# A change to a kernel

A Trainium2 kernel in raw Bass. Each change is traced through the code before it is run; then its result is given, and at the end why.

## The inputs

From the reference program:

~~~python
D_MODEL = 1024
BATCH = 1
SEQ = 256
DEPTH = 2
DEC_BATCH = 8
DEC_SEQ = 1
PAST_LEN = 2048
PAGE_SIZE = 128
N_META = 16
EPS = 1e-6
N_EVEN = (DEPTH + 1) // 2
N_ODD = DEPTH // 2
D_POOL = D_MODEL // 2
POOL_WINDOWS = (2, 4, 8, 16)
N_POOL_GROUPS = len(POOL_WINDOWS)
POOL_GROUP = D_POOL // N_POOL_GROUPS
POOL_BUF = max(POOL_WINDOWS) - 1
D_SSM = D_MODEL - D_POOL
SSM_GROUP = 16
N_SSM_GROUPS = D_SSM // SSM_GROUP
SSM_STATE = 64
D_FF = 2816
GLA_HEADS = 4
GLA_DK = D_MODEL // 2 // GLA_HEADS
GLA_DV = D_MODEL // GLA_HEADS
GLA_KEY = GLA_HEADS * GLA_DK
GLA_VAL = GLA_HEADS * GLA_DV
GLA_GATE_RANK = 16
GLA_GATE_NORM = 16.0
GLA_CHUNK = 64
META_PAD = (-N_META) % GLA_CHUNK
N_EXPERTS = 8
TOP_K = 2
D_EXPERT = 896
kernel_name = "hybrid_pool_s5_gla_moe_step"
~~~

The reference program's inputs, by name, type and shape:

~~~text
x_prompt: float32 [1, 256, 1024]
x_sample: float32 [8, 1, 1024]
state_pool: float32 [1, 8, 15, 512]
state_s5_re: float32 [1, 8, 32, 64]
state_s5_im: float32 [1, 8, 32, 64]
state_gla: float32 [1, 8, 4, 128, 256]
meta_tokens: float32 [16, 1024]
norm_mix_e: float32 [1, 1024]
w_in_e: float32 [1, 1024, 1024]
w_pool: float32 [1, 4, 128, 128]
pool_scale: float32 [1, 512]
s5_a_re: float32 [1, 32, 64]
s5_a_im: float32 [1, 32, 64]
s5_log_dt: float32 [1, 32]
s5_b_re: float32 [1, 32, 64, 16]
s5_b_im: float32 [1, 32, 64, 16]
s5_c_re: float32 [1, 32, 16, 64]
s5_c_im: float32 [1, 32, 16, 64]
s5_d: float32 [1, 512]
w_glu: float32 [1, 512, 512]
b_glu: float32 [1, 512]
w_out_e: float32 [1, 1024, 1024]
norm_ffn_e: float32 [1, 1024]
ffn_w1: float32 [1, 1024, 2816]
ffn_w3: float32 [1, 1024, 2816]
ffn_w2: float32 [1, 2816, 1024]
norm_mix_o: float32 [1, 1024]
w_in_o: float32 [1, 1024, 3072]
w_gk1: float32 [1, 1024, 16]
w_gk2: float32 [1, 16, 512]
b_gk: float32 [1, 512]
gla_norm: float32 [1, 256]
w_out_o: float32 [1, 1024, 1024]
norm_ffn_o: float32 [1, 1024]
w_router: float32 [1, 1024, 8]
moe_w1: float32 [1, 8, 1024, 896]
moe_w3: float32 [1, 8, 1024, 896]
moe_w2: float32 [1, 8, 896, 1024]
norm_final: float32 [1024]
~~~

## The kernel

This version passes the check below. Parts that the changes do not touch are left out, as marked.

~~~python
import math
import concourse.bass as bass
from concourse import mybir
from contextlib import ExitStack
F32 = mybir.dt.float32
U32 = mybir.dt.uint32
ALU = mybir.AluOpType
ACT = mybir.ActivationFunctionType
AX = mybir.AxisListType
P = 128
D = 1024
DC = D // P
NPROMPT = 272
NSAMP = 8
T = NPROMPT + NSAMP
EPS = 1e-6
NG = 4
PAST = 15
ST = 16
FF = 2816
FC = FF // P
H = 4
DV = 256
VC = DV // P
CH = 68
NCH = NPROMPT // CH
SUB = 17
NSUB = CH // SUB
MID = SUB // 2
NE = 8
EC = 896 // P
CAP = 128
EW = EC * P
HW = EW // 2
NRT = 3
RT = -(-T // NRT)
RT0 = [0, RT, T - RT]
UT = 16
UNIT = UT * P
SLOTS = 11
W_IN_E, W_GLU, W_OUT_E = 0, 4, 5
FFN_UP = W_OUT_E + 4
FFN_DOWN = FFN_UP + FC
W_IN_O = FFN_DOWN + FC * DC // UT
W_OUT_O = W_IN_O + 12
MOE = W_OUT_O + 4
DENSE_POOL, DENSE_GLU, DENSE_OUT, DENSE_DOWN, DENSE_IN_O, DENSE_OUT_O, DENSE_MOE = 8, 12, 16, 24, 32, 56, 64
GATED0 = 4
V_NORM = [0, 8, 16, 24, 32]
V_PSCALE, V_D, V_BGLU, V_BGK, V_GNORM = 40, 44, 48, 52, 56
NVEC = 58
C_ID, C_ONE, C_MASK, C_IOTA = 0, 128, 256, 324
C_CNT, C_RESET, C_EPS = C_IOTA + P, C_IOTA + P + 64, C_IOTA + P + 64 + NPROMPT
C_OWN = C_EPS + 1
C_SLOT = C_OWN + NRT
NCST = C_SLOT + 1
TWO_PI = 2 * math.pi
# ... lines 58 to 60 left out
ROUND = 12582912.0
def build(nc, xT_d, vecs_d, cst_d, sel_d, s5p_d, h0_d, bblk_d, cblk_d, past_d, wpool_d, main_d,
# ... lines 63 to 65 left out
    with ctx:
        def sb(name, shape, dt=F32):
            return ctx.enter_context(nc.sbuf_tensor(name, shape, dt))
        def sem(name):
            return ctx.enter_context(nc.semaphore(name))
        ring = sb("ring", [P, SLOTS, UNIT])
        xT = sb("xT", [P, DC, T])
        xn = sb("xn", [P, DC, T])
        sq = sb("sq", [P, DC, T])
        rstd = sb("rstd", [P, T])
        vecs = sb("vecs", [P, NVEC])
# ... lines 77 to 79 left out
        W = 22400
        work = sb("work", [P, W])
        at = [0]
        def region(*shape, rows=P):
            n = int(math.prod(shape))
            v = work[0:rows, at[0]:at[0] + n]
            at[0] += n
            assert at[0] <= W, at[0]
            if len(shape) == 2:
                v = v.rearrange("p (a b) -> p a b", a=shape[0])
            if len(shape) == 3:
                v = v.rearrange("p (a b c) -> p a b c", a=shape[0], b=shape[1])
            return v
        cosT = region(ST, NPROMPT)
        sinT = region(ST, NPROMPT)
        dyn = at[0]
        tabA = region(ST, P)
        tabB = region(ST, P)
        at[0] = dyn
        rotA = region(2, NPROMPT)
        rotB = region(2, NPROMPT)
        scanned = region(2, 2, NPROMPT)
        backC = region(2, 2, NPROMPT)
        backS = region(2, 2, NPROMPT)
        sig = backC.rearrange("p a b c -> p (a b c)")[:, 0:2 * T].rearrange("p (a b) -> p a b", a=2)
        cblk = region(2, ST, 32)
        cf = region(3, ST, 32)
        bblk = region(4, 2, P)
        ycat = region(DC, T)
        upad = region(NG, 16 + NPROMPT)
        z = upad.rearrange("p a b -> p (a b)")[:, 0:4 * T].rearrange("p (a b) -> p a b", a=4)
        pbuf = region(NG, NSAMP * 16).rearrange("p g (b t) -> p g b t", b=NSAMP)
        h0 = region(2, ST, NSAMP)
        buS = region(2, ST, NSAMP)
        hS = region(2, ST, NSAMP)
        par = region(20, ST)
        s5p = region(3, ST)
        wpool = region(NG, P)
        glast = region(2, ST)
        nhi = region(ST, NSAMP)
        at[0] = 0
        hF = region(FC, T)
        silF = region(3, T)
        at[0] = 0
        qT = region(H, T)
        kT = region(H, T)
# ... lines 126 to 128 left out
        bT = region(H, NPROMPT)
        mark = at[0]
        qd = region(H, NPROMPT)
        kd = [region(H, NCH * SUB * (i + 1)) for i in range(NSUB)]
        samp1 = work[:, mark:mark + 2 * H * DV].rearrange("p (a b c) -> p a b c", a=2, b=H)
        gl = work[:, mark:mark + H * T].rearrange("p (a b) -> p a b", a=H)
        qe = region(H, NPROMPT)
        ke = region(H, NPROMPT)
# ... lines 137 to 139 left out
        S = region(H, DV)
        samp0 = region(2, H, DV)
        samp = [samp0, samp1]
        vblk_at = at[0]
        vblk = region(2, 2 * DV, rows=NSAMP)
        ktokS = region(H * P, rows=NSAMP)
        vtokS = region(H * DV, rows=NSAMP)
        egS = region(H, NSAMP)
        gk1 = region(DC, 16)
        gk2 = work[0:16, vblk_at:vblk_at + H * P]
        low = work[0:16, mark:mark + T]
        rms = gx
        assert at[0] <= W - 560 - DC * NE, at[0]
        at[0] = W - 560 - DC * NE
        assert at[0] >= 0
        router = region(DC, NE)
        oT = xn
        vtok = [sq[0:CH, 0:4, :].rearrange("p a b -> p (a b)")[:, 0:H * DV],
                sq[0:CH, 4:8, :].rearrange("p a b -> p (a b)")[:, 0:H * DV]]
        oG = vT
        at[0] = 0
        xtok = region(NRT, D, rows=RT)
        selT = region(NE, T)
        pick = region(NRT, CAP, rows=RT)
        xg = region(DC, CAP)
        silG = region(2, HW)
# ... lines 166 to 179 left out
        base = region(2, rows=1)
        assert at[0] <= W - 560 - DC * NE, at[0]
        at[0] = W - 560
        rt = region(16, NRT * NE, rows=RT)
        rsc = region(8, NRT, rows=RT)
        rtile = [rt[:, n].rearrange("p (t e) -> p t e", t=NRT) for n in range(16)]
        lg, pr, mx8, ix, gates, oh2, taken, postok, gover = rtile[:9]
        idx = sb("idx", [RT, NRT * 8], U32)
        more = sb("more", [1, 1], mybir.dt.int32)
        ringf = ring[:, :, :].rearrange("p s n -> p (s n)")
        up_slot = [ringf[:, k * 2 * EW:(k + 1) * 2 * EW] for k in range(DC)]
        down_slot = [ringf[:, DC * 2 * EW + f * D:DC * 2 * EW + (f + 1) * D] for f in range(EC)]
        banks = [ctx.enter_context(nc.psum_tensor(f"bank{i}", [P, 512], F32)) for i in range(2)]
        pairs = [ctx.enter_context(nc.psum_tensor(f"pair{i}", [P, 2, 512], F32)) for i in range(3)]
        slot_full = [sem(f"slot_full{s}") for s in range(SLOTS)]
        units_used = sem("units_used")
        x_loaded, s5_loaded, late_loaded = sem("x_loaded"), sem("s5_loaded"), sem("late_loaded")
        cst_loaded = sem("cst_loaded")
        l1_loaded = sem("l1_loaded")
        sel_loaded = sem("sel_loaded")
        x_ready = sem("x_ready")
        sq_ready, ss_ready, std_ready, xn_ready = (sem(n) for n in ("sq_ready", "ss_ready", "std_ready", "xn_ready"))
        dve_link, act_link, pool_link = sem("dve_link"), sem("act_link"), sem("pool_link")
        dense_done = sem("dense_done")
        u_copied = sem("u_copied")
        s5_dt, s5_arg, s5_trig, s5_tab = sem("s5_dt"), sem("s5_arg"), sem("s5_trig"), sem("s5_tab")
        bu_done, bu_rot = sem("bu_done"), sem("bu_rot")
        scan_done, back_done, y_done, y_out = sem("scan_done"), sem("back_done"), sem("y_done"), sem("y_out")
        hs_ready, ys_done = sem("hs_ready"), sem("ys_done")
        d_ready, pool_out = sem("d_ready"), sem("pool_out")
        z_ready, sig_ready, gated = sem("z_ready"), sem("sig_ready"), sem("gated")
        up_done, sil_done = sem("up_done"), sem("sil_done")
        states_out, pool_states = sem("states_out"), sem("pool_states")
        s5_folded, yp_out = sem("s5_folded"), sem("yp_out")
        s5_states = sem("s5_states")
        low_done, low_copied, gk_done, gx_ready, gl_ready, b_ready = (
            sem(n) for n in ("low_done", "low_copied", "gk_done", "gx_ready", "gl_ready", "b_ready"))
        q_copied = sem("q_copied")
        dec_arg, dec_exp, dec_ready = sem("dec_arg"), sem("dec_exp"), sem("dec_ready")
# ... lines 219 to 244 left out
        def unit_end(n):
            if n < W_GLU:
                return dense_done, 2 * (n + 1)
            if n == W_GLU:
                return dense_done, DENSE_GLU + 4
            if n < FFN_UP:
                return dense_done, DENSE_OUT + 2 * (n - W_OUT_E + 1)
            if n < FFN_DOWN:
                return up_done, n - FFN_UP + 1
            if n < W_IN_O:
                return dense_done, DENSE_DOWN + -(-UT * (n - FFN_DOWN + 1) // FC)
            if n < W_OUT_O:
                return dense_done, DENSE_IN_O + 2 * (n - W_IN_O + 1)
            return dense_done, DENSE_OUT_O + 2 * (n - W_OUT_O + 1)
        def back(i, length):
            return 3 if i >= 3 else i + length - max(x for x in range(length) if x % 3 == i)
        def bc(ap, shape):
            return ap.broadcast_to(shape)
        def tokens(ap, h=None):
            return ap[:, :, 0:NPROMPT]
        block = ctx.enter_context(nc.Block())
        @block.sync
        def _(sp):
            for n in range(MOE):
                if n >= SLOTS:
                    sp.wait_ge(*unit_end(n - SLOTS))
                sp.dma_start(ring[:, n % SLOTS, :], main_d[n, :, :]).then_inc(slot_full[n % SLOTS], 16)
            def load_up(e, k, done):
                sp.dma_start(up_slot[k], up_d[bass.ds(e * DC + k, 1), :, :].rearrange("o p n -> p (o n)")
                             ).then_inc(done, 16)
            def load_down(e, f, done):
                sp.dma_start(down_slot[f], down_d[bass.ds(e * EC + f, 1), :, :].rearrange("o p n -> p (o n)")
                             ).then_inc(done, 16)
            def wait_main(slot):
                first, last = slot
                sp.wait_ge(*unit_end(max(n for n in range(MOE) if first // UNIT <= n % SLOTS <= (last - 1) // UNIT)))
            for k in range(DC):
                wait_main((k * 2 * EW, (k + 1) * 2 * EW))
                load_up(0, k, up_full[k])
            for f in range(EC):
                wait_main((DC * 2 * EW + f * D, DC * 2 * EW + (f + 1) * D))
                load_down(0, f, down_full[f])
            with sp.Fori(1, NE) as e:
                for k in range(DC):
                    sp.wait_ge(up_used, DC * e + (k + 1 - DC))
                    load_up(e, k, up_full[k])
                for f in range(EC):
                    sp.wait_ge(down_used, EC * e + (f + 1 - EC))
                    load_down(e, f, down_full[f])
            sp.wait_ge(more_ready, 1)
            flag = sp.value_load(more[0:1, 0:1], min_val=0, max_val=1)
            with sp.If(flag):
                def load_all(e):
                    for k in range(DC):
                        load_up(e, k, fb_full)
                    for f in range(EC):
                        load_down(e, f, fb_full)
                sp.wait_ge(fb_gbc, NE)
                load_all(0)
                with sp.Fori(1, NE) as e:
                    sp.wait_ge(fb_down, DC * e)
                    load_all(e)
        @block.gpsimd
        def _(pool):
            for j in range(ST):
                pool.wait_ge(scan_done, j + 1)
                if j >= 2:
                    pool.wait_ge(y_done, j - 1)
                g = scanned[:, j % 2]
                nc.gpsimd.tensor_tensor(backC[:, j % 2], g, bc(cosT[:, j:j + 1, :], [P, 2, NPROMPT]), ALU.mult)
                nc.gpsimd.tensor_tensor(backS[:, j % 2], g, bc(sinT[:, j:j + 1, :], [P, 2, NPROMPT]),
                                        ALU.mult).then_inc(back_done, 1)
            pool.wait_ge(s5_states, 1)
            pool.dma_start(s5p_out, glast).then_inc(states_out, 16)
            pool.wait_ge(hs_ready, 1)
            pool.dma_start(s5s_out, hS).then_inc(states_out, 16)
            pool.wait_ge(str_copied, 3)
            for n in range(NSAMP // 2 * H):
                b, h = 2 * (n // H), n % H
                if n >= 2:
                    pool.wait_ge(outer_done, n - 1)
                nc.gpsimd.tensor_tensor(vblk[:, n % 2].rearrange("p (b v) -> p b v", b=2),
                                        bc(vtokS[:, h * DV:(h + 1) * DV].unsqueeze(1), [NSAMP, 2, DV]),
                                        bc(cst[0:NSAMP, C_ID + b:C_ID + b + 2].unsqueeze(2), [NSAMP, 2, DV]),
                                        ALU.mult).then_inc(vblk_ready, 1)
            pool.wait_ge(S_ready, H * NCH)
            pool.dma_start(glap_d, S).then_inc(states_out, 16)
            pool.wait_ge(states_out, 3 * 16)
        @block.scalar
        def _(act):
            links = [0]
            def link(ins):
                links[0] += 1
                ins.then_inc(act_link, 1)
                act.wait_ge(act_link, links[0])
            act.dma_start(xT[:, :, :], xT_d).then_inc(x_loaded, 16)
            act.dma_start(cst[:, :], cst_d).then_inc(cst_loaded, 16)
            act.dma_start(vecs[:, :], vecs_d).then_inc(cst_loaded, 16)
            act.dma_start(s5p, s5p_d).then_inc(s5_loaded, 16)
            act.dma_start(cblk, cblk_d).then_inc(late_loaded, 16)
            act.dma_start(bblk, bblk_d).then_inc(late_loaded, 16)
            act.dma_start(h0, h0_d).then_inc(late_loaded, 16)
            act.dma_start(pbuf[:, :, :, 0:PAST], past_d).then_inc(late_loaded, 16)
            act.dma_start(wpool, wpool_d).then_inc(late_loaded, 16)
            def squares(i, k):
                if i:
                    act.wait_ge(x_ready, 8 * (i - 1) + k + 1)
                nc.scalar.activation(sq[:, k, :], xT[:, k, :], ACT.Square).then_inc(sq_ready, 1)
            def std(i):
                act.wait_ge(ss_ready, i + 1)
                nc.scalar.activation(rstd[:, :], pairs[2][:, 1, 0:T], ACT.Sqrt, scale=1.0 / D,
                                     bias=cst[:, C_EPS:C_EPS + 1]).then_inc(std_ready, 1)
            act.wait_ge(s5_loaded, 16)
            nc.scalar.activation(par[:, 0], s5p[:, 2], ACT.Exp).then_inc(s5_dt, 1)
            act.wait_ge(x_loaded, 16)
            for k in range(DC):
                squares(0, k)
            act.wait_ge(s5_arg, 1)
            nc.scalar.activation(par[:, 3], par[:, 1], ACT.Exp)
            nc.scalar.activation(par[:, 4], par[:, 2], ACT.Sin)
            nc.scalar.activation(par[:, 5], par[:, 6], ACT.Sin).then_inc(s5_trig, 1)
            act.wait_ge(cst_loaded, 2 * 16)
            std(0)
            def copy_u(o):
                act.wait_ge(dense_done, o + 1)
                if o < 4:
                    nc.scalar.copy(ycat[:, 4 + o, :], banks[o % 2][:, 0:T]).then_inc(u_copied, 1)
                else:
                    g = o - 4
                    act.wait_ge(late_loaded, 5 * 16)
                    nc.scalar.copy(upad[:, g, 16:], banks[o % 2][:, 0:NPROMPT])
                    nc.scalar.copy(pbuf[:, g, :, PAST], banks[o % 2][:, NPROMPT:T]).then_inc(u_copied, 1)
# ... lines 377 to 424 left out
            DB = DENSE_IN_O
# ... lines 426 to 463 left out
            def load_pair(p):
                act.dma_start(samp[p % 2], sgla_d[:, 2 * p:2 * p + 2]).then_inc(samp_loaded[p % 2], 16)
# ... lines 466 to 479 left out
            for k in range(DC):
                nc.scalar.activation(sq[:, k, :], oT[:, k, :], ACT.Square).then_inc(osq_ready, 1)
            for h in range(H):
                act.wait_ge(oss_done, h + 1)
# ... lines 484 to 500 left out
            def copy_tokens(e):
                for u in range(2):
                    act.wait_ge(gath_done, 2 * e + (u + 1))
                    nc.scalar.copy(xg[:, 4 * u:4 * u + 4, :],
                                   banks[u][:, :].rearrange("p (a b) -> p a b", a=4)).then_inc(xg_copied, 1)
            def silu_and_transposes(e):
                act.wait_ge(up_used, DC * e + DC)
                nc.scalar.activation(silG, pairs[0][:, :, 0:HW], ACT.Silu).then_inc(silg_done, 1)
                for u in range(2):
                    n = 4 if u == 0 else EC - 4
                    act.wait_ge(tr_done, 2 * e + (u + 1))
                    nc.scalar.copy(hG[:, 4 * u:4 * u + n, :],
                                   banks[u][:, 0:n * CAP].rearrange("p (a b) -> p a b", a=n)).then_inc(hT_copied, 1)
            def copy_output(e):
                act.wait_ge(down_used, EC * e + EC)
                for u in range(2):
                    nc.scalar.copy(yS[:, u * 512:(u + 1) * 512], pairs[2][:, u, :]).then_inc(y_copied, 1)
# ... lines 518 to 540 left out
            for k in range(DC):
                act.wait_ge(x_ready, 8 * (3 + NE) + k + 1 - 8 + 0)
                nc.scalar.activation(sq[:, k, :], xT[:, k, :], ACT.Square).then_inc(sq_ready, 1)
            std(4)
            for k in range(DC):
                act.wait_ge(xn_ready, 8 * 4 + k + 1)
                act.dma_start(yT_d[:, k, :], xn[:, k, :]).then_inc(y_saved, 16)
            for s in (0, 1):
                act.wait_ge(samp_saved[s], 16 * NSAMP // 4)
# ... lines 550 to 552 left out
        def _(dve):
            links = [0]
            def link(ins):
                links[0] += 1
                ins.then_inc(dve_link, 1)
                dve.wait_ge(dve_link, links[0])
            v = nc.vector
            scr = sq[:, :, :].rearrange("p a b -> p (a b)")
            def normalize(i):
                dve.wait_ge(std_ready, i + 1)
                link(v.reciprocal(rstd[:, :], rstd[:, :]))
                for k in range(DC):
                    w = V_NORM[i] + k
                    v.scalar_tensor_tensor(xn[:, k, :], xT[:, k, :], vecs[:, w:w + 1], rstd[:, :],
                                           ALU.mult, ALU.mult).then_inc(xn_ready, 1)
            def residual(first):
                for m in range(DC):
                    dve.wait_ge(dense_done, first + m + 1)
                    v.tensor_tensor(xT[:, m, :], xT[:, m, :], banks[m % 2][:, 0:T], ALU.add).then_inc(x_ready, 1)
            (dt, ardt, ang, mag, sn, cs, carg, lbr, lbi, fr, fi, pc, ps, t0, t1, t2, t3, t4) = (
                par[:, n] for n in range(18))
            are, aim = s5p[:, 0], s5p[:, 1]
            dve.wait_ge(s5_loaded, 16)
            dve.wait_ge(s5_dt, 1)
            v.tensor_tensor(ardt, are, dt, ALU.mult)
            link(v.tensor_tensor(ang, aim, dt, ALU.mult))
            link(v.tensor_scalar(t0, ang, 1.0 / TWO_PI, ROUND, ALU.mult, ALU.add))
            link(v.tensor_scalar(t0, t0, -ROUND, None, ALU.add))
            for part in (PI_1, PI_2, PI_3):
                link(v.scalar_tensor_tensor(ang, t0, -part, ang, ALU.mult, ALU.add))
            link(v.tensor_scalar(ang, ang, math.pi - 1e-6, -math.pi + 1e-6, ALU.min, ALU.max))
            link(v.scalar_tensor_tensor(t1, ang, -1.0, ang, ALU.mult, ALU.max))
            v.tensor_scalar(carg, t1, -1.0, math.pi / 2, ALU.mult, ALU.add).then_inc(s5_arg, 1)
            v.memset(upad[:, :, 0:16], 0.0)
            dve.wait_ge(cst_loaded, 2 * 16)
            normalize(0)
            dve.wait_ge(s5_trig, 1)
            v.tensor_tensor(lbr, mag, cs, ALU.mult)
            v.tensor_tensor(lbi, mag, sn, ALU.mult)
            v.tensor_tensor(t1, are, are, ALU.mult)
            link(v.tensor_tensor(t2, aim, aim, ALU.mult))
            link(v.tensor_tensor(t1, t1, t2, ALU.add))
            link(v.reciprocal(t1, t1))
            link(v.tensor_scalar(t0, lbr, -1.0, None, ALU.add))
            v.tensor_tensor(fr, t0, are, ALU.mult)
            v.tensor_tensor(t3, lbi, aim, ALU.mult)
            v.tensor_tensor(fi, lbi, are, ALU.mult)
            link(v.tensor_tensor(t4, t0, aim, ALU.mult))
            v.tensor_tensor(fr, fr, t3, ALU.add)
            link(v.tensor_tensor(fi, fi, t4, ALU.subtract))
            v.tensor_tensor(fr, fr, t1, ALU.mult)
            v.tensor_tensor(fi, fi, t1, ALU.mult)
            v.memset(cosT[:, :, 0:1], 1.0)
            v.memset(sinT[:, :, 0:1], 0.0)
            v.tensor_copy(pc, cs)
            link(v.tensor_copy(ps, sn))
            n = 1
            while n < NPROMPT:
                m = min(n, NPROMPT - n)
                c0, s0 = cosT[:, :, 0:m], sinT[:, :, 0:m]
                c1, s1 = cosT[:, :, n:n + m], sinT[:, :, n:n + m]
                A, B = tabA[:, :, 0:m], tabB[:, :, 0:m]
                pcb, psb = bc(pc.unsqueeze(2), [P, ST, m]), bc(ps.unsqueeze(2), [P, ST, m])
                v.tensor_tensor(A, c0, pcb, ALU.mult)
                link(v.tensor_tensor(B, s0, psb, ALU.mult))
                link(v.tensor_tensor(c1, A, B, ALU.subtract))
                v.tensor_tensor(A, c0, psb, ALU.mult)
                link(v.tensor_tensor(B, s0, pcb, ALU.mult))
                v.tensor_tensor(s1, A, B, ALU.add)
                v.tensor_tensor(t0, pc, pc, ALU.mult)
                v.tensor_tensor(t2, ps, ps, ALU.mult)
                link(v.tensor_tensor(t3, pc, ps, ALU.mult))
                v.tensor_tensor(pc, t0, t2, ALU.subtract)
                link(v.tensor_tensor(ps, t3, t3, ALU.add))
                n *= 2
            dve.wait_ge(late_loaded, 5 * 16)
            cr, ci = cblk[:, 0], cblk[:, 1]
            frb, fib = bc(fr.unsqueeze(2), [P, ST, 32]), bc(fi.unsqueeze(2), [P, ST, 32])
            w0 = scr[:, 0:512].rearrange("p (a b) -> p a b", a=ST)
            w1 = scr[:, 512:1024].rearrange("p (a b) -> p a b", a=ST)
            v.tensor_tensor(w0, cr, frb, ALU.mult)
            link(v.tensor_tensor(w1, ci, fib, ALU.mult))
            v.tensor_tensor(cf[:, 0], w0, w1, ALU.subtract)
            link(v.tensor_tensor(cf[:, 1], w1, w0, ALU.subtract))
            v.tensor_tensor(w0, cr, fib, ALU.mult)
            link(v.tensor_tensor(w1, ci, frb, ALU.mult))
            link(v.tensor_tensor(w0, w0, w1, ALU.add))
            v.tensor_scalar(cf[:, 2], w0, -1.0, None, ALU.mult).then_inc(s5_folded, 1)
            def windows():
                dve.wait_ge(u_copied, 8)
                cnt = cst[:, C_CNT:C_CNT + 64].rearrange("p (g t) -> p g t", g=NG)
                L = 16 + NPROMPT
                cur = upad
                bufs = [scr[:, 0:4 * L].rearrange("p (g t) -> p g t", g=4),
                        scr[:, 4 * L:7 * L].rearrange("p (g t) -> p g t", g=3)]
                for g in range(NG):
                    w = 1 << g
                    new = bufs[0][:, g:4, :] if g % 2 == 0 else bufs[1][:, g - 1:3, :]
                    old = cur[:, 1:, :] if g else upad
                    s0 = 2 * w - 1
                    link(v.tensor_tensor(new[:, :, s0:], old[:, :, s0:], old[:, :, s0 - w:L - w], ALU.add))
                    link(v.tensor_scalar(ycat[:, g, 0:NPROMPT], new[:, 0, 16:], 1.0 / (2 * w), None, ALU.mult))
                    link(v.tensor_tensor(ycat[:, g, 0:16], new[:, 0, 16:32], cnt[:, g, :], ALU.mult))
                    link(v.tensor_tensor(ycat[:, g, 0:NPROMPT], ycat[:, g, 0:NPROMPT], upad[:, g, 16:],
                                         ALU.subtract))
                    link(v.tensor_reduce(t4[:, 0:NSAMP], pbuf[:, g, :, 16 - 2 * w:], AX.X, ALU.add))
                    v.scalar_tensor_tensor(ycat[:, g, NPROMPT:T], t4[:, 0:NSAMP], 1.0 / (2 * w), pbuf[:, g, :, PAST],
                                           ALU.mult, ALU.subtract).then_inc(d_ready, 1)
                    cur = new
            def skip(c):
                dve.wait_ge(y_done, 4 * c + 4)
                if c == 0:
                    dve.wait_ge(pool_states, 2 * 16)
                v.scalar_tensor_tensor(z[:, c, 0:NPROMPT], ycat[:, 4 + c, 0:NPROMPT], vecs[:, V_D + c:V_D + c + 1],
                                       pairs[2][:, c % 2, 0:NPROMPT], ALU.mult, ALU.add).then_inc(yp_out, 1)
            for j in range(ST):
                dve.wait_ge(bu_done, j + 1)
                src = pairs[j % 2][:, :, 0:NPROMPT]
                v.tensor_copy(buS[:, :, j, :], pairs[j % 2][:, :, NPROMPT:T])
                v.tensor_tensor(rotA, src, bc(cosT[:, j:j + 1, :], [P, 2, NPROMPT]), ALU.mult)
                ins = v.tensor_tensor(rotB, src, bc(sinT[:, j:j + 1, :], [P, 2, NPROMPT]), ALU.mult)
                ins.then_inc(bu_rot, 1)
                dve.wait_ge(bu_rot, j + 1)
                v.tensor_tensor(rotA[:, 0], rotA[:, 0], rotB[:, 1], ALU.add)
                link(v.tensor_tensor(rotA[:, 1], rotA[:, 1], rotB[:, 0], ALU.subtract))
                if j >= 2:
                    dve.wait_ge(back_done, j - 1)
                g = scanned[:, j % 2]
                m = bc(mag[:, j:j + 1], [P, NPROMPT])
                v.tensor_tensor_scan(g[:, 0], m, rotA[:, 0], 0.0, ALU.mult, ALU.add)
                v.tensor_tensor_scan(g[:, 1], m, rotA[:, 1], 0.0, ALU.mult, ALU.add).then_inc(scan_done, 1)
                dve.wait_ge(scan_done, j + 1)
                v.tensor_copy(glast[:, :, j:j + 1], g[:, :, NPROMPT - 1:])
                if j == 6:
                    windows()
                if j % 4 == 3 and j >= 7:
                    skip(j // 4 - 1)
            skip(3)
            shp = [P, ST, NSAMP]
            q = [scr[:, 128 * n:128 * n + 128].rearrange("p (a b) -> p a b", a=ST) for n in range(8)]
            def wide(a):
                return bc(a.unsqueeze(2), shp)
            v.tensor_tensor(q[0], h0[:, 0], wide(lbr), ALU.mult)
            v.tensor_tensor(q[1], h0[:, 1], wide(lbi), ALU.mult)
            v.tensor_tensor(q[2], buS[:, 0], wide(fr), ALU.mult)
            v.tensor_tensor(q[3], buS[:, 1], wide(fi), ALU.mult)
            v.tensor_tensor(q[4], h0[:, 1], wide(lbr), ALU.mult)
            v.tensor_tensor(q[5], h0[:, 0], wide(lbi), ALU.mult)
            v.tensor_tensor(q[6], buS[:, 1], wide(fr), ALU.mult)
            link(v.tensor_tensor(q[7], buS[:, 0], wide(fi), ALU.mult))
            v.tensor_tensor(q[0], q[0], q[1], ALU.subtract)
            v.tensor_tensor(q[2], q[2], q[3], ALU.subtract)
            v.tensor_tensor(q[4], q[4], q[5], ALU.add)
            link(v.tensor_tensor(q[6], q[6], q[7], ALU.add))
            v.tensor_tensor(hS[:, 0], q[0], q[2], ALU.add)
            link(v.tensor_tensor(hS[:, 1], q[4], q[6], ALU.add))
            v.tensor_scalar(nhi, hS[:, 1], -1.0, None, ALU.mult).then_inc(hs_ready, 1)
            cL, sL = cosT[:, :, NPROMPT - 1], sinT[:, :, NPROMPT - 1]
            def times(a, b):
                v.tensor_tensor(t0, glast[:, 0], a, ALU.mult)
                v.tensor_tensor(t1, glast[:, 1], b, ALU.mult)
                v.tensor_tensor(t2, glast[:, 0], b, ALU.mult)
                link(v.tensor_tensor(t3, glast[:, 1], a, ALU.mult))
                v.tensor_tensor(glast[:, 0], t0, t1, ALU.subtract)
                return v.tensor_tensor(glast[:, 1], t2, t3, ALU.add)
            link(times(cL, sL))
            times(fr, fi).then_inc(s5_states, 1)
# ... lines 720 to 737 left out
            dve.wait_ge(gl_ready, 1)
            link(v.scalar_tensor_tensor(gx, gx, 0.0, gl, ALU.min, ALU.subtract))
            link(v.tensor_scalar(gx, gx, 1.0 / 16.0, None, ALU.mult))
            for h in range(H):
# ... lines 742 to 746 left out
            HN = H * NCH
            v.tensor_tensor(qd.rearrange("p h (n s) -> p (h n) s", s=SUB), b_sub,
                            bc(b_sub[:, :, MID:MID + 1], [P, HN * NSUB, SUB]), ALU.subtract).then_inc(dec_arg, 1)
            for i in range(NSUB):
                w = SUB * (i + 1)
                r = SUB * i + MID
                v.tensor_tensor(kd[i].rearrange("p h (n s) -> p (h n) s", s=w), bc(b_ch[:, :, r:r + 1], [P, HN, w]),
                                b_ch[:, :, 0:w], ALU.subtract).then_inc(dec_arg, 1)
            v.tensor_tensor(ke.rearrange("p h (n s) -> p (h n) s", s=CH), bc(b_ch[:, :, CH - 1:CH], [P, HN, CH]),
                            b_ch, ALU.subtract).then_inc(dec_arg, 1)
            v.tensor_copy(elast.rearrange("p h n -> p (h n)").unsqueeze(2), b_ch[:, :, CH - 1:CH]).then_inc(dec_arg, 1)
            k4 = kT[:, :, 0:NPROMPT].rearrange("p h (n s) -> p h n s", s=CH)
            dve.wait_ge(q_copied, 8)
# ... lines 760 to 817 left out
            normalize(3)
            shp = [RT, NRT, NE]
            mx, sm, den = (rsc[:, n] for n in range(3))
            iota = bc(cst[0:RT, C_IOTA:C_IOTA + NE].unsqueeze(1), shp)
            own = bc(cst[0:RT, C_OWN:C_OWN + NRT].unsqueeze(2), shp)
            for b in (0, 1):
                dve.wait_ge(samp_saved[b], 16 * NSAMP // 4)
            dve.wait_ge(states_out, 3 * 16)
            v.memset(onesT, 1.0)
            dve.wait_ge(logit_done, 1)
            lp = banks[0][0:RT, 0:NRT * NE].rearrange("p (t e) -> p t e", t=NRT)
            link(v.tensor_reduce(mx, lp, AX.X, ALU.max))
            v.tensor_tensor(lg, lp, bc(mx.unsqueeze(2), shp), ALU.subtract).then_inc(shifted, 1)
            dve.wait_ge(exped, 1)
            link(v.tensor_reduce(sm, lg, AX.X, ALU.add))
            link(v.reciprocal(sm, sm))
            link(v.tensor_tensor(pr, lg, bc(sm.unsqueeze(2), shp), ALU.mult))
            for t in range(NRT):
                link(v.max(mx8[:, t, :], pr[:, t, :]))
                link(v.max_index(idx[:, t * 8:(t + 1) * 8], mx8[:, t, :], pr[:, t, :]))
            link(v.tensor_copy(ix.rearrange("p t e -> p (t e)"), idx[:, :]))
            v.tensor_tensor(gates, iota, bc(ix[:, :, 0:1], shp), ALU.is_equal)
            link(v.tensor_tensor(oh2, iota, bc(ix[:, :, 1:2], shp), ALU.is_equal))
            v.tensor_tensor(taken, gates, oh2, ALU.add).then_inc(taken_ready, 1)
            link(v.tensor_tensor(den, mx8[:, :, 0], mx8[:, :, 1], ALU.add))
            link(v.reciprocal(den, den))
            v.tensor_tensor(gates, gates, bc(mx8[:, :, 0:1], shp), ALU.mult)
            link(v.tensor_tensor(oh2, oh2, bc(mx8[:, :, 1:2], shp), ALU.mult))
            link(v.tensor_tensor(gates, gates, oh2, ALU.add))
            link(v.tensor_tensor(gates, gates, bc(den.unsqueeze(2), shp), ALU.mult))
            dve.wait_ge(mtr_done, 1)
            link(v.tensor_copy(mT, banks[1][0:NE, 0:T]))
# ... lines 850 to 852 left out
            dve.wait_ge(ptr_done, 1)
            link(v.tensor_scalar(postok, banks[0][0:RT, 0:NRT * NE].rearrange("p (t e) -> p t e", t=NRT),
                                 1.0, None, ALU.add))
            link(v.tensor_tensor(postok, postok, own, ALU.mult))
            link(v.tensor_scalar(postok, postok, -1.0, None, ALU.add))
            link(v.tensor_reduce(top, banks[0][0:1, 64:64 + NE], AX.X, ALU.max))
            link(v.tensor_scalar(top, top, float(CAP), None, ALU.is_gt))
            v.tensor_copy(more[0:1, 0:1], top).then_inc(more_ready, 1)
            link(v.tensor_scalar(gover, postok, float(CAP), None, ALU.is_ge))
            link(v.tensor_tensor(gover, gover, gates, ALU.mult))
            def make_pick(e):
                v.tensor_tensor(pick, bc(cst[0:RT, C_IOTA:C_IOTA + CAP].unsqueeze(1), [RT, NRT, CAP]),
                                bc(postok[:, :, bass.ds(e, 1)], [RT, NRT, CAP]), ALU.is_equal).then_inc(pick_ready, 1)
            def copy_gates(e):
                dve.wait_ge(gate_done, e + 1)
                v.tensor_copy(gslot, pairs[2][:, 0, 0:1]).then_inc(gate_copied, 1)
            def hidden(e):
                dve.wait_ge(gate_copied, e + 1)
                dve.wait_ge(silg_done, e + 1)
                v.scalar_tensor_tensor(hs, pairs[1][:, :, 0:HW], gslot[:, 0:1], silG, ALU.mult, ALU.mult
                                       ).then_inc(hs_ready2, 1)
            def add_output(e):
                for m in range(DC):
                    dve.wait_ge(sc_done, DC * e + (m + 1))
                    v.tensor_tensor(xT[:, m, :], xT[:, m, :], banks[m % 2][:, 0:T], ALU.add).then_inc(x_ready, 1)
# ... lines 878 to 913 left out
        def _(pe):
            mm = nc.tensor.matmul
            def slot(n):
                return ring[:, n % SLOTS, :].rearrange("p (t m) -> p t m", m=P)
            def unit_loaded(n):
                pe.wait_ge(slot_full[n % SLOTS], 16 * (n // SLOTS + 1))
# ... lines 920 to 934 left out
            def dense(d, unit, tile, kc, rhs, ready=None):
                bank_free(d)
                for k in range(kc):
                    n = unit + (tile + k) // UT
                    if k == 0 or (tile + k) % UT == 0:
                        unit_loaded(n)
                    if ready is not None:
                        pe.wait_ge(ready[0], ready[1] + k + 1)
                    last = mm(banks[d % 2][:, 0:T], slot(n)[:, (tile + k) % UT, :], rhs[:, k, :],
                              start=(k == 0), stop=(k == kc - 1))
                last.then_inc(dense_done, 1)
            def sum_squares(i):
                for k in range(DC):
                    pe.wait_ge(sq_ready, DC * i + k + 1)
                    last = mm(pairs[2][:, 1, 0:T], ones, sq[:, k, :], start=(k == 0), stop=(k == DC - 1))
                last.then_inc(ss_ready, 1)
            pe.wait_ge(cst_loaded, 2 * 16)
            sum_squares(0)
            def project_in(o):
                dense(o, W_IN_E, DC * o, DC, xn, (xn_ready, 0) if o == 0 else None)
# ... lines 955 to 957 left out
            def y_tile(j):
                c, r = j // 4, 32 * (j % 4)
                if j == 0:
                    pe.wait_ge(s5_folded, 1)
                if j % 4 == 0 and c >= 2:
                    pe.wait_ge(yp_out, c - 1)
                pe.wait_ge(back_done, j + 1)
                out = pairs[2][r:r + 32, c % 2, 0:NPROMPT]
                mm(out, cf[:, 0, j, :], backC[:, j % 2, 0], start=True, stop=False)
                mm(out, cf[:, 1, j, :], backS[:, j % 2, 1], start=False, stop=False)
                mm(out, cf[:, 2, j, :], backS[:, j % 2, 0], start=False, stop=False)
                mm(out, cf[:, 2, j, :], backC[:, j % 2, 1], start=False, stop=True).then_inc(y_done, 1)
            for j in range(ST):
# ... lines 971 to 973 left out
                if j >= 2:
                    pe.wait_ge(bu_rot, j - 1)
                for x in range(2):
                    last = mm(pairs[j % 2][:, x, 0:T], bblk[r:r + 32, c, x, :], ycat[r:r + 32, 4 + c, :],
                              start=True, stop=True)
                last.then_inc(bu_done, 1)
                if j < 6:
                    project_in(2 + j)
# ... lines 982 to 1122 left out
            for t in range(NRT):
# ... lines 1124 to 1128 left out
                last.then_inc(xtr_done, 1)
            def expert_rows(src):
                for t in (NRT - 1, *range(NRT - 1)):
                    last = nc.tensor.transpose(banks[1][0:NE, RT0[t]:RT0[t] + RT], src[:, t, :],
                                               cst[0:RT, C_ID:C_ID + RT])
                return last
# ... lines 1135 to 1147 left out
            def gather(e):
                pe.wait_ge(pick_ready, e + 1)
                for t in range(NRT):
                    last = mm(pairs[2][:, 0, 0:1], pick[:, t, :], gates[:, t, bass.ds(e, 1)],
                              start=(t == 0), stop=(t == NRT - 1))
                last.then_inc(gate_done, 1)
                for k in range(DC):
                    for t in range(NRT):
                        last = mm(banks[k // 4][:, (k % 4) * CAP:(k % 4 + 1) * CAP], xtok[:, t, k * P:(k + 1) * P],
                                  pick[:, t, :], start=(t == 0), stop=(t == NRT - 1))
                    if k % 4 == 3:
                        last.then_inc(gath_done, 1)
            def up(e):
                for k in range(DC):
                    if k % 4 == 0:
                        pe.wait_ge(xg_copied, 2 * e + (k // 4 + 1))
                    pe.wait_ge(up_full[k], 16 * e + 16)
                    for x in range(2):
                        for u in range(2):
                            last = mm(pairs[x][:, u, 0:HW], xg[:, k, :],
                                      up_slot[k][:, x * EW + u * HW:x * EW + (u + 1) * HW],
                                      start=(k == 0), stop=(k == DC - 1))
                    last.then_inc(up_used, 1)
            def scatter(e):
                pe.wait_ge(y_copied, 2 * e + 2)
                for m in range(DC):
                    if m >= 2:
                        pe.wait_ge(x_ready, DC * e + (3 * DC + m - 1))
                    mm(banks[m % 2][:, 0:T], yS[:, m * P:(m + 1) * P],
                       selT[:, bass.ds(e, 1), :].rearrange("p a b -> p (a b)"), start=True, stop=True
                       ).then_inc(sc_done, 1)
            def transposes(e):
                pe.wait_ge(hs_ready2, e + 1)
                for f in range(EC):
                    h = hs.rearrange("p a b -> p (a b)")[:, f * P:(f + 1) * P]
                    last = nc.tensor.transpose(banks[f // 4][:, (f % 4) * CAP:(f % 4 + 1) * CAP], h, ident)
                    if f in (3, EC - 1):
                        last.then_inc(tr_done, 1)
            def down(e):
                pe.wait_ge(hT_copied, 2 * e + 2)
                for f in range(EC):
                    pe.wait_ge(down_full[f], 16 * e + 16)
                    for u in range(2):
                        last = mm(pairs[2][:, u, :], hG[:, f, :], down_slot[f][:, u * 512:(u + 1) * 512],
                                  start=(f == 0), stop=(f == EC - 1))
                    last.then_inc(down_used, 1)
            pe.wait_ge(selT_ready, NE)
            pe.wait_ge(xtr_copied, NRT)
            gather(0)
            up(0)
# ... lines 1198 to 1247 left out
def kernel(**inputs):
# ... lines 1249 to 1254 left out
    def features(x):
        return x.reshape(x.shape[0], -1, P).transpose(2, 1, 0)
    def tiles(w):
        K, M = w.shape
        return w.reshape(K // P, P, M // P, P).transpose(2, 0, 1, 3)
    def units(t, n):
        t = t.reshape(-1, n, P, P)
        return t.transpose(0, 2, 1, 3).reshape(t.shape[0], P, n * P)
    x = np.concatenate([a["meta_tokens"], a["x_prompt"][0], a["x_sample"][:, 0]], axis=0)
    ins = {"xT": features(x)}
# ... lines 1265 to 1284 left out
    def states(s):
        s = s.reshape(s.shape[:-2] + (ST, P))
        return np.moveaxis(np.moveaxis(s, -1, 0), -1, 1)
    G = 2 * ST
# ... lines 1289 to 1319 left out
    for name, v in ins.items():
        v = np.ascontiguousarray(v)
        arrays["in_" + name] = v
        args.append(nc.dram_tensor("in_" + name, v.shape, mb.dt.from_np(v.dtype), kind="ExternalInput").ap())
    for name, shape in outs:
        args.append(nc.dram_tensor("out_" + name, shape, mb.dt.float32, kind="ExternalOutput").ap())
# ... lines 1326 to 1331 left out
    s5p = o["s5prompt"].transpose(1, 2, 0).reshape(2, 1, 1, G, 64)
# ... lines 1333 to 1338 left out
~~~

## The check

Each version is built for the chip and then run in the instruction-level simulator with its race detector on. The run must end, and the outputs must be finite and agree with the reference within bounds. A version can fail by a data race, a semaphore race, a deadlock, NaN or inf, wrong values, a read of memory that it has not written, or a refusal by the build. The simulator fills memory that was never written with NaN and refuses most reads of bytes that still belong to an earlier tile.

## Change 1, to the kernel above

~~~diff
--- before.py
+++ after.py
@@ -35,6 +35,7 @@
 NRT = 3
 RT = -(-T // NRT)
 RT0 = [0, RT, T - RT]
+TDVE = 9
 UT = 16
 UNIT = UT * P
 SLOTS = 11
@@ -96,8 +97,8 @@
         tabA = region(ST, P)
         tabB = region(ST, P)
         at[0] = dyn
-        rotA = region(2, NPROMPT)
-        rotB = region(2, NPROMPT)
+        rotA = region(2, 2, NPROMPT)
+        rotB = sq[:, :, :].rearrange("p a b -> p (a b)")[:, 0:4 * NPROMPT].rearrange("p (j x t) -> p j x t", j=2, x=2)
         scanned = region(2, 2, NPROMPT)
         backC = region(2, 2, NPROMPT)
         backS = region(2, 2, NPROMPT)
@@ -202,8 +203,8 @@
         dve_link, act_link, pool_link = sem("dve_link"), sem("act_link"), sem("pool_link")
         dense_done = sem("dense_done")
         u_copied = sem("u_copied")
-        s5_dt, s5_arg, s5_trig, s5_tab = sem("s5_dt"), sem("s5_arg"), sem("s5_trig"), sem("s5_tab")
-        bu_done, bu_rot = sem("bu_done"), sem("bu_rot")
+        s5_dt, s5_arg, s5_trig, s5_pow = sem("s5_dt"), sem("s5_arg"), sem("s5_trig"), sem("s5_pow")
+        bu_done, bu_rot, rot_ready = sem("bu_done"), sem("bu_rot"), sem("rot_ready")
         scan_done, back_done, y_done, y_out = sem("scan_done"), sem("back_done"), sem("y_done"), sem("y_out")
         hs_ready, ys_done = sem("hs_ready"), sem("ys_done")
         d_ready, pool_out = sem("d_ready"), sem("pool_out")
@@ -262,9 +263,37 @@
             return ap.broadcast_to(shape)
         def tokens(ap, h=None):
             return ap[:, :, 0:NPROMPT]
+        NLINK = 1 + 4 * math.ceil(math.log2(NPROMPT))
+        def rotation_tables(eng, link, lo, hi):
+            cT, sT = cosT[:, lo:hi], sinT[:, lo:hi]
+            pc, ps, t0, t2, t3 = (par[:, n, lo:hi] for n in (11, 12, 13, 15, 16))
+            eng.memset(cT[:, :, 0:1], 1.0)
+            link(eng.memset(sT[:, :, 0:1], 0.0))
+            n = 1
+            while n < NPROMPT:
+                m = min(n, NPROMPT - n)
+                c0, s0 = cT[:, :, 0:m], sT[:, :, 0:m]
+                A, B = tabA[:, lo:hi, 0:m], tabB[:, lo:hi, 0:m]
+                shp = [P, hi - lo, m]
+                pcb, psb = pc.unsqueeze(2).broadcast_to(shp), ps.unsqueeze(2).broadcast_to(shp)
+                eng.tensor_tensor(A, c0, pcb, ALU.mult)
+                eng.tensor_tensor(t0, pc, pc, ALU.mult)
+                eng.tensor_tensor(t2, ps, ps, ALU.mult)
+                eng.tensor_tensor(t3, pc, ps, ALU.mult)
+                link(eng.tensor_tensor(B, s0, psb, ALU.mult))
+                link(eng.tensor_tensor(cT[:, :, n:n + m], A, B, ALU.subtract))
+                eng.tensor_tensor(A, c0, psb, ALU.mult)
+                link(eng.tensor_tensor(B, s0, pcb, ALU.mult))
+                eng.tensor_tensor(pc, t0, t2, ALU.subtract)
+                eng.tensor_tensor(ps, t3, t3, ALU.add)
+                link(eng.tensor_tensor(sT[:, :, n:n + m], A, B, ALU.add))
+                n *= 2
         block = ctx.enter_context(nc.Block())
         @block.sync
         def _(sp):
+            sp.wait_ge(s5_loaded, 16)
+            sp.wait_ge(cst_loaded, 2 * 16)
+            sp.wait_ge(x_loaded, 16)
             for n in range(MOE):
                 if n >= SLOTS:
                     sp.wait_ge(*unit_end(n - SLOTS))
@@ -306,6 +335,13 @@
                     load_all(e)
         @block.gpsimd
         def _(pool):
+            links = [0]
+            def link(ins):
+                links[0] += 1
+                ins.then_inc(pool_link, 1)
+                pool.wait_ge(pool_link, links[0])
+            pool.wait_ge(s5_pow, 1)
+            rotation_tables(nc.gpsimd, link, TDVE, ST)
             for j in range(ST):
                 pool.wait_ge(scan_done, j + 1)
                 if j >= 2:
@@ -337,10 +373,10 @@
                 links[0] += 1
                 ins.then_inc(act_link, 1)
                 act.wait_ge(act_link, links[0])
+            act.dma_start(s5p, s5p_d).then_inc(s5_loaded, 16)
             act.dma_start(xT[:, :, :], xT_d).then_inc(x_loaded, 16)
             act.dma_start(cst[:, :], cst_d).then_inc(cst_loaded, 16)
             act.dma_start(vecs[:, :], vecs_d).then_inc(cst_loaded, 16)
-            act.dma_start(s5p, s5p_d).then_inc(s5_loaded, 16)
             act.dma_start(cblk, cblk_d).then_inc(late_loaded, 16)
             act.dma_start(bblk, bblk_d).then_inc(late_loaded, 16)
             act.dma_start(h0, h0_d).then_inc(late_loaded, 16)
@@ -602,29 +638,10 @@
             link(v.tensor_tensor(fi, fi, t4, ALU.subtract))
             v.tensor_tensor(fr, fr, t1, ALU.mult)
             v.tensor_tensor(fi, fi, t1, ALU.mult)
-            v.memset(cosT[:, :, 0:1], 1.0)
-            v.memset(sinT[:, :, 0:1], 0.0)
-            v.tensor_copy(pc, cs)
-            link(v.tensor_copy(ps, sn))
-            n = 1
-            while n < NPROMPT:
-                m = min(n, NPROMPT - n)
-                c0, s0 = cosT[:, :, 0:m], sinT[:, :, 0:m]
-                c1, s1 = cosT[:, :, n:n + m], sinT[:, :, n:n + m]
-                A, B = tabA[:, :, 0:m], tabB[:, :, 0:m]
-                pcb, psb = bc(pc.unsqueeze(2), [P, ST, m]), bc(ps.unsqueeze(2), [P, ST, m])
-                v.tensor_tensor(A, c0, pcb, ALU.mult)
-                link(v.tensor_tensor(B, s0, psb, ALU.mult))
-                link(v.tensor_tensor(c1, A, B, ALU.subtract))
-                v.tensor_tensor(A, c0, psb, ALU.mult)
-                link(v.tensor_tensor(B, s0, pcb, ALU.mult))
-                v.tensor_tensor(s1, A, B, ALU.add)
-                v.tensor_tensor(t0, pc, pc, ALU.mult)
-                v.tensor_tensor(t2, ps, ps, ALU.mult)
-                link(v.tensor_tensor(t3, pc, ps, ALU.mult))
-                v.tensor_tensor(pc, t0, t2, ALU.subtract)
-                link(v.tensor_tensor(ps, t3, t3, ALU.add))
-                n *= 2
+            link(v.tensor_copy(pc, cs))
+            v.tensor_copy(ps, sn).then_inc(s5_pow, 1)
+            dve.wait_ge(s5_pow, 1)
+            rotation_tables(nc.vector, link, 0, TDVE)
             dve.wait_ge(late_loaded, 5 * 16)
             cr, ci = cblk[:, 0], cblk[:, 1]
             frb, fib = bc(fr.unsqueeze(2), [P, ST, 32]), bc(fi.unsqueeze(2), [P, ST, 32])
@@ -638,13 +655,14 @@
             link(v.tensor_tensor(w1, ci, frb, ALU.mult))
             link(v.tensor_tensor(w0, w0, w1, ALU.add))
             v.tensor_scalar(cf[:, 2], w0, -1.0, None, ALU.mult).then_inc(s5_folded, 1)
+            dve.wait_ge(s5_folded, 1)
             def windows():
                 dve.wait_ge(u_copied, 8)
                 cnt = cst[:, C_CNT:C_CNT + 64].rearrange("p (g t) -> p g t", g=NG)
                 L = 16 + NPROMPT
                 cur = upad
-                bufs = [scr[:, 0:4 * L].rearrange("p (g t) -> p g t", g=4),
-                        scr[:, 4 * L:7 * L].rearrange("p (g t) -> p g t", g=3)]
+                bufs = [xn[:, :, :].rearrange("p a b -> p (a b)")[:, 0:4 * L].rearrange("p (g t) -> p g t", g=4),
+                        scr[:, 4 * NPROMPT:4 * NPROMPT + 3 * L].rearrange("p (g t) -> p g t", g=3)]
                 for g in range(NG):
                     w = 1 << g
                     new = bufs[0][:, g:4, :] if g % 2 == 0 else bufs[1][:, g - 1:3, :]
@@ -665,28 +683,40 @@
                     dve.wait_ge(pool_states, 2 * 16)
                 v.scalar_tensor_tensor(z[:, c, 0:NPROMPT], ycat[:, 4 + c, 0:NPROMPT], vecs[:, V_D + c:V_D + c + 1],
                                        pairs[2][:, c % 2, 0:NPROMPT], ALU.mult, ALU.add).then_inc(yp_out, 1)
+            def scan(j):
+                if j >= 2:
+                    dve.wait_ge(back_done, j - 1)
+                dve.wait_ge(rot_ready, j + 1)
+                g = scanned[:, j % 2]
+                m = bc(mag[:, j:j + 1], [P, NPROMPT])
+                v.tensor_tensor_scan(g[:, 0], m, rotA[:, j % 2, 0], 0.0, ALU.mult, ALU.add)
+                v.tensor_tensor_scan(g[:, 1], m, rotA[:, j % 2, 1], 0.0, ALU.mult, ALU.add).then_inc(scan_done, 1)
+            def last_state(j):
+                dve.wait_ge(scan_done, j + 1)
+                v.tensor_copy(glast[:, :, j:j + 1], scanned[:, j % 2, :, NPROMPT - 1:])
             for j in range(ST):
+                if j == TDVE:
+                    dve.wait_ge(pool_link, NLINK)
                 dve.wait_ge(bu_done, j + 1)
                 src = pairs[j % 2][:, :, 0:NPROMPT]
+                A, B = rotA[:, j % 2], rotB[:, j % 2]
                 v.tensor_copy(buS[:, :, j, :], pairs[j % 2][:, :, NPROMPT:T])
-                v.tensor_tensor(rotA, src, bc(cosT[:, j:j + 1, :], [P, 2, NPROMPT]), ALU.mult)
-                ins = v.tensor_tensor(rotB, src, bc(sinT[:, j:j + 1, :], [P, 2, NPROMPT]), ALU.mult)
-                ins.then_inc(bu_rot, 1)
+                v.tensor_tensor(A, src, bc(cosT[:, j:j + 1, :], [P, 2, NPROMPT]), ALU.mult)
+                v.tensor_tensor(B, src, bc(sinT[:, j:j + 1, :], [P, 2, NPROMPT]), ALU.mult).then_inc(bu_rot, 1)
+                if j:
+                    scan(j - 1)
                 dve.wait_ge(bu_rot, j + 1)
-                v.tensor_tensor(rotA[:, 0], rotA[:, 0], rotB[:, 1], ALU.add)
-                link(v.tensor_tensor(rotA[:, 1], rotA[:, 1], rotB[:, 0], ALU.subtract))
-                if j >= 2:
-                    dve.wait_ge(back_done, j - 1)
-                g = scanned[:, j % 2]
-                m = bc(mag[:, j:j + 1], [P, NPROMPT])
-                v.tensor_tensor_scan(g[:, 0], m, rotA[:, 0], 0.0, ALU.mult, ALU.add)
-                v.tensor_tensor_scan(g[:, 1], m, rotA[:, 1], 0.0, ALU.mult, ALU.add).then_inc(scan_done, 1)
-                dve.wait_ge(scan_done, j + 1)
-                v.tensor_copy(glast[:, :, j:j + 1], g[:, :, NPROMPT - 1:])
+                v.tensor_tensor(A[:, 0], A[:, 0], B[:, 1], ALU.add)
+                v.tensor_tensor(A[:, 1], A[:, 1], B[:, 0], ALU.subtract).then_inc(rot_ready, 1)
+                if j:
+                    last_state(j - 1)
                 if j == 6:
                     windows()
-                if j % 4 == 3 and j >= 7:
-                    skip(j // 4 - 1)
+                if j % 4 == 0 and j >= 8:
+                    skip(j // 4 - 2)
+            scan(ST - 1)
+            last_state(ST - 1)
+            skip(2)
             skip(3)
             shp = [P, ST, NSAMP]
             q = [scr[:, 128 * n:128 * n + 128].rearrange("p (a b) -> p a b", a=ST) for n in range(8)]
@@ -833,8 +863,11 @@
             link(v.reciprocal(sm, sm))
             link(v.tensor_tensor(pr, lg, bc(sm.unsqueeze(2), shp), ALU.mult))
             for t in range(NRT):
-                link(v.max(mx8[:, t, :], pr[:, t, :]))
-                link(v.max_index(idx[:, t * 8:(t + 1) * 8], mx8[:, t, :], pr[:, t, :]))
+                last = v.max(mx8[:, t, :], pr[:, t, :])
+            link(last)
+            for t in range(NRT):
+                last = v.max_index(idx[:, t * 8:(t + 1) * 8], mx8[:, t, :], pr[:, t, :])
+            link(last)
             link(v.tensor_copy(ix.rearrange("p t e -> p (t e)"), idx[:, :]))
             v.tensor_tensor(gates, iota, bc(ix[:, :, 0:1], shp), ALU.is_equal)
             link(v.tensor_tensor(oh2, iota, bc(ix[:, :, 1:2], shp), ALU.is_equal))
~~~

### Trace

1. Hunks in order.
 - `TDVE = 9` is a new constant.
 - `rotA` becomes `region(2, 2, NPROMPT)`; `rotB` moves into `sq`, floats 0 to 1088.
 - `s5_tab` is replaced by `s5_pow`; `rot_ready` is added.
 - `rotation_tables(eng, link, lo, hi)` and `NLINK` are added, touching `cosT`, `sinT`, `tabA`, `tabB` and `par` rows 11, 12, 13, 15, 16.
 - `sp` waits on `s5_loaded`, `cst_loaded` and `x_loaded` before its ring loads.
 - `pool` gets a `link` on `pool_link` and builds table rows 9 to 15 before its back-rotation loop.
 - The load of `s5p` moves first on `act`.
 - The DVE table loop is replaced by rows 0 to 8; a wait on `s5_folded` is added; the `windows` buffers move to `xn` and `scr`.
 - The main DVE loop is skewed: `scan(j-1)` and `last_state(j-1)` inside trip j, with `skip` shifted.
 - Router `max` and `max_index` are each grouped under one link.

2. Layout of `work` from `dyn`, in floats per partition. `tabA` is 16*128 = 2048, so 0 to 2048; `tabB` is 2048 to 4096. After `at[0] = dyn`, the new `rotA` is 2*2*272 = 1088, so 0 to 1088. `scanned` is 1088 to 2176, `backC` 2176 to 3264, `backS` 3264 to 4352. The old `rotA` plus `rotB` was 544 + 544 = 1088, so every later region keeps its place and no space is added.

3. `NLINK`: n runs 1, 2, 4, ..., 256, nine trips. Each trip links B, the cosine write, B again and the sine write, which is 4. With the memset link the count is 1 + 36 = 37. `NLINK` is 1 + 4*ceil(log2 272) = 1 + 4*9 = 37. Only `pool` increments `pool_link` in the printed lines, so the threshold is met exactly at the end of Pool's tables. At n = 128, m = 128 and at n = 256, m = 16, so `tabA[:, lo:hi, 0:m]` stays inside its row.

4. Data flow within a table trip. t0, t2 and t3 are issued before the linked B; pc and ps are rewritten after the second B link, by which time both A products that read them are covered. The next trip reads pc, ps and the new columns after the last link. The initial pc and ps: `link(v.tensor_copy(pc, cs))`, then `v.tensor_copy(ps, sn).then_inc(s5_pow, 1)`, and Pool waits for `s5_pow` 1. `par` numbers 11, 12, 13, 15, 16 match pc, ps, t0, t2, t3 in the unpacking. Pool's operands are all SBUF and each Q7 core stays on its own partitions. This part holds.

5. Do the two engines share rows while the tables are built? For `cosT`, `sinT` and `par`, DVE has 0 to 8 and Pool 9 to 15. DVE reads `cosT[:, 9:10]` first in trip 9, after `dve.wait_ge(pool_link, NLINK)`. `times` uses full-width t0 to t3, much later. `windows` uses t4, number 17, which Pool does not touch. Those names are disjoint.

6. Do the scratch tables collide with what aliases them? Pool's rows of `tabA` are 9*128 = 1152 to 2048. That lies inside `scanned`, 1088 to 2176: `scanned[:, 0]` is 1088 to 1632 and `scanned[:, 1]` is 1632 to 2176. Pool's rows of `tabB` are 3200 to 4096, inside `backC` and `backS`, which only Pool writes and only after its own tables. The question is therefore whether DVE can write `scanned` before Pool finishes.

7. DVE trip 0 does the rotations and increments `rot_ready`; no scan. Trip 1 waits `bu_done` 2, rotates into `rotA[:, 1]`, and calls `scan(0)`: `if j >= 2` is false, so the only wait is `dve.wait_ge(rot_ready, 1)`, DVE's own. It then issues `v.tensor_tensor_scan(g[:, 0], ...)` on `scanned[:, 0, 0]`, floats 1088 to 1360, followed by 1360 to 1632. Trip 2 calls `scan(1)`, again with no `back_done` wait, and writes 1632 to 2176. `scan(2)` in trip 3 is the first to wait for `back_done` 1.

8. Could some other chain carry Pool's completion to DVE before `scan(0)`? The wait on `pool_link` sits under `if j == TDVE`, trip 9. `bu_done` comes from PE, whose printed waits there are `bu_rot`, and which takes u tiles copied by `act`; a few PE lines before the matmul are left out and unchanged. Pool's stream before its tables holds only `pool.wait_ge(s5_pow, 1)`, and inside them only `pool_link` increments. Its first other signal is `back_done`, after `pool.wait_ge(scan_done, 1)`, which itself needs `scan(0)`. An unchanged wait elsewhere cannot be met by Pool's tables, because the earlier Pool stream had no `pool_link` increments. So nothing orders `scan(0)` after Pool's use of `tabA`.

9. Would timing keep them apart? Pool's large products cover about 272*7*6 = 11,400 elements. The Trainium skill puts a two-input GPSIMD `tensor_tensor` near 2.6 cycles per element at 1.2 GHz, about 25 µs plus overhead. DVE has 272*9*6 = 14,700 elements at one per cycle of 0.96 GHz, about 15 µs, then the short fold and two rotations. Overlap in time is plausible, and the absence of an ordering does not depend on it. In the earlier code DVE alone wrote the tables, so its own links ordered table against scan.

10. Remaining places. `rotB` in `sq`: squares are read by PE before `ss_ready`, hence before `std_ready` and `normalize(0)`; w0 and w1 sit in floats 0 to 1024, and DVE waits `s5_folded` before trip 0. `bufs[1]` is 1088 to 1952, past `rotB` and below 2240. `bufs[0]` uses 1152 floats of `xn` after `u_copied` 8, so the eight input projections have read `xn`.

11. The skewed loop. `scan(j-1)` needs only `bu_done` j+1. `skip(0)` at j = 8 waits `y_done` 4, supplied by scans 0 to 3; `y_tile(8)` then needs `yp_out` 1. `skip(1)` at j = 12 serves `y_tile(12)`. The placement of `y_tile` calls in PE's loop is left out, so a cycle there can be neither shown nor fully excluded. `q` overwrites `rotB` only after `rot_ready` 16. On `sp`, the three new waits depend on loads that `act` issues unconditionally at its start. Router: all three `max` precede one link and all three `max_index` the next, each to its own slice, with `idx` read after the second.

12. Weighing. The table arithmetic, link count and moved buffers hold. The finding is the alias between Pool's `tabA` rows 9 to 12 and `scanned[:, 0]`: DVE writes in trip 1, while Pool's completion is awaited only in trip 9. The missing order is structural and comes early in the program. Wrong values could follow from it, but a race detector should meet the unordered accesses first. The forecast is a data race on SBUF.

Verdict before the run: it fails with a data race (chance of passing: 4 in 100).

### Result

The version failed with a data race.

~~~text
RaceCondition: Single-core race (core 0)
WRITE(work) without proper synchronization with prior op READ(work) which is Pool instruction #18, but this WRITE is only synchronized with Pool instructions through #4.
Prior Instruction I-504 :  PL TensorTensor out=[dt.float32@work_set+6801:[[22400, 128], [272, 7]]] in=[dt.float32@work_set+9856:[[22400, 128], [128, 7]], dt.float32@work_set+11904:[[22400, 128], [128, 7]]] op=AluOpType.add  update:S[pool_link]++1
Current Instruction I-1495 : DVE TensorScalarPtr wait:S[rot_ready]>=1 out=[dt.float32@work_set+9792:[[22400, 128], [1, 272]]] in=[dt.float32@work_set+21360:[[22400, 128], [0, 272]], 0, dt.float32@work_set+8704:[[22400, 128], [1, 272]]] op0=AluOpType.mult reverse0=False op1=AluOpType.add reverse1=False apply_transpose=False is_tensor_scalar_addr=False is_scalar_tensor_tensor=True is_tensor_tensor_scan=True negate_second_output=False 
~~~

## Trying a fix

Steps 6 to 8 found it: `scan(0)` (I-1495) writes 9792, `scanned[:, 0, 0]`; Pool's I-504 reads `tabA` row 9 at 9856. Packing each engine's scratch together puts all of Pool's inside `backC` and `backS`, keeping the trip 9 wait.

~~~diff
--- before.py
+++ after.py
@@ -95,6 +95,5 @@
         sinT = region(ST, NPROMPT)
         dyn = at[0]
-        tabA = region(ST, P)
-        tabB = region(ST, P)
+        tabs = region(2 * ST, P)
         at[0] = dyn
         rotA = region(2, 2, NPROMPT)
@@ -274,5 +273,5 @@
                 m = min(n, NPROMPT - n)
                 c0, s0 = cT[:, :, 0:m], sT[:, :, 0:m]
-                A, B = tabA[:, lo:hi, 0:m], tabB[:, lo:hi, 0:m]
+                A, B = tabs[:, 2 * lo:lo + hi, 0:m], tabs[:, lo + hi:2 * hi, 0:m]
                 shp = [P, hi - lo, m]
                 pcb, psb = pc.unsqueeze(2).broadcast_to(shp), ps.unsqueeze(2).broadcast_to(shp)
~~~

From `dyn`, DVE's scratch takes floats 0 to 2304 and Pool's 2304 to 4096, past `scanned`, which ends at 2176. DVE's last 128 floats reach into `backC`, which Pool writes only after `scan_done` 1, behind DVE's links. The total stays 4096. The remaining risk is the skewed loop: the placement of the `y_tile` calls is left out and could hide a deadlock, though a call after the next `bu_done` is likely. Chance of passing: 88 in 100.

The patched version passed the check.

The run confirms that separating the scratch removes the race, with `TDVE = 9` and the skewed loop kept; the patched version was not run on a chip. The patch cures the fault and gives up no overlap or part of the change, adding no wait. The forecast's remark on `y_tile` was a guess at left-out lines; no deadlock appeared. The moved `rotB`, the `windows` buffers and the router hunk were not tested alone.

## Why change 1 failed

The rule is from the code and message: reused bytes need an order across engines. In the original kernel DVE alone wrote the tables, and its own `link` calls ordered scratch against scan. The Trainium skill's big-picture page calls unsynchronized concurrent access a real hazard, so a chip can give wrong values: if Pool is still building its tables when `scan(0)` writes, tables or scans are corrupted (not run).

The trace in hindsight. Steps 6 to 8 decided it. One clause of step 6 is false: it says that only Pool writes `backC` and `backS`, but DVE's rows 0 to 8 of `tabB`, floats 2048 to 3200, reach into `backC` from 2176, and `sig` is a view of `backC`'s first 560 floats, used in lines left out. The forecast does not rest on that clause. In step 11, "needs only `bu_done` j+1" is too narrow: `scan(j-1)` also waits for `rot_ready` and, from `scan(2)` on, for `back_done`. For the same reason step 12's "awaited only in trip 9" is false: `scan(2)` in trip 3 already waits for `back_done` 1, which Pool raises only after its tables; `scan(0)` still comes before that wait. Recounted: `NLINK` 37, about 11,400 and 14,700 elements, `bufs[1]` at 1088 to 1952. Step 9 rests on estimated timing. Steps 8 and 11 rest partly on left-out PE lines. The patched version keeps the skewed loop, so the cycle doubt of step 11 is settled for the simulator; the `rotB` and `windows` moves of step 10 passed along with it.

To carry over. When part of one engine's work moves to a second engine, list every later buffer that aliases its scratch, and find the order, direct or through a chain of waits, that puts each first write after the second engine's last use of those bytes; where there is none, add one or move the scratch, as the patch does.
